# A change to a kernel

A Trainium2 kernel in raw Bass. Each change is traced through the code before it is run; then its result is given, and at the end why.

## The inputs

From the reference program:

~~~python
D_MODEL = 1024
BATCH = 1
SEQ = 2048
DEPTH = 1
D_MIX = D_MODEL
POOL_WINDOWS = (2, 4, 8, 16)
N_POOL_GROUPS = len(POOL_WINDOWS)
POOL_WIDTH = D_MIX // 4
POOL_GROUP = POOL_WIDTH // N_POOL_GROUPS
DIFF_WIDTH = D_MIX // 2
DIFF_HEAD_DIM = 64
DIFF_HEADS = DIFF_WIDTH // (2 * DIFF_HEAD_DIM)
SB_WIDTH = D_MIX - POOL_WIDTH - DIFF_WIDTH
SB_HEAD_DIM = 64
SB_HEADS = SB_WIDTH // SB_HEAD_DIM
D_IN = POOL_WIDTH + 3 * DIFF_WIDTH + 3 * SB_WIDTH
D_FF = -(-(8 * D_MODEL) // (3 * 256)) * 256
Q_BLOCK = 128
EPS = 1e-6
_first_inputs = first_inputs
_narrow_inputs = first_inputs
CHUNK = 128
MIX_WIDTH = D_MODEL
GMLP_WIDTH = MIX_WIDTH // 2
GMLP_GROUP_DIM = 128
N_GMLP_GROUPS = GMLP_WIDTH // GMLP_GROUP_DIM
RET_WIDTH = MIX_WIDTH - GMLP_WIDTH
RET_HEAD_DIM = 128
N_RET_HEADS = RET_WIDTH // RET_HEAD_DIM
ROPE_THETA = 10000.0
PROJ_SIZES = [GMLP_WIDTH, GMLP_WIDTH, GMLP_WIDTH, RET_WIDTH, RET_WIDTH, RET_WIDTH, RET_WIDTH]
PROJ_WIDTH = sum(PROJ_SIZES)
def setup_inputs(seed=0):
    out = dict(first_inputs(seed))
    for name, value in second_inputs(seed + 1).items():
        if name != "x":
            out[name + "_2"] = value
    return out
def setup_inputs(seed=0):
    import zlib
    import numpy as np
    out = dict(_drawn_inputs(seed))
    spreads = {}
    factors = {'lam_q1': 8.0, 'g_pre_2': 2.8, 'ret_gn_g_2': 2.67}
    for name, (base, spread) in spreads.items():
        noise = np.random.default_rng([zlib.crc32(name.encode()), seed]).standard_normal(out[name].shape)
        drawn = base * np.exp(spread * noise) if base else spread * noise
        out[name] = __import__('jax').numpy.asarray(drawn.astype(out[name].dtype))
    for name, factor in factors.items():
        out[name] = (out[name] * factor).astype(out[name].dtype)
    return out
~~~

## The kernel

This version passes the check below. Parts that the changes do not touch are left out, as marked.

~~~python
import itertools
import math
from collections import deque
from contextlib import ExitStack
import numpy as np
import concourse.bass as bass
from concourse import mybir
F32 = mybir.dt.float32
FR = mybir.dt.float32r
I32 = mybir.dt.int32
BF = mybir.dt.bfloat16
ACT = mybir.ActivationFunctionType
ALU = mybir.AluOpType
AX = mybir.AxisListType.X
S = 2048
# ... lines 16 to 22 left out
NG = 11
# ... lines 24 to 65 left out
    def inc(self, name, event, by=1):
        if name not in self.sems:
            self.sems[name] = self.ctx.enter_context(self.nc.semaphore(name))
        self.count[name] = self.count.get(name, 0) + by
        self.at[event] = (name, self.count[name])
        return self.sems[name], by
# ... lines 72 to 80 left out
        self.engine, self.sig, self.seen = engine, sig, {}
    def wait_ge(self, *event):
        if isinstance(self.engine, Counting):
            return
        name, value = self.sig.at[event]
        if self.seen.get(name, 0) < value:
            self.engine.wait_ge(self.sig.sems[name], value)
            self.seen[name] = value
class Ring:
    def __init__(self, n, held=()):
        self.held = [()] * n
# ... lines 92 to 94 left out
    def take(self, *freed):
        i = self.n % len(self.held)
        self.n += 1
        before, self.held[i] = self.held[i], freed
        return i, before
# ... lines 100 to 133 left out
def order_of_work():
    steps = []
    do = steps.append
# ... lines 137 to 142 left out
    def rstd(stream, key, n, c0, width, after, src="ss"):
        do(("rstd", key, n, c0, width, tuple(after), src, tuple(used_rstd[stream])))
        del used_rstd[stream][:]
    used_rstd = {"proj": [], "att": []}
    def projections():
        bank = Ring(4)
        staged = Ring(4)
        mm = {"n": 0}
        late = []
        puts = []
        def put_later(step):
            if puts:
                do(puts.pop(0))
            if step:
                puts.append(step)
        def after(us, *steps):
            chores.append((spent["proj"] + us, steps))
# ... lines 160 to 162 left out
        def flush(held=0):
            while late:
                late.pop(0)(held)
# ... lines 166 to 177 left out
            w = wt["used"]
            while wt["split"] < 2 * w + 2:
                split_half()
            wt["used"] += 1
            if ahead:
                split_half()
            return w
        def turn_round(rd, g, made, kind, free, evr=None, held=0, kps=range(4)):
# ... lines 186 to 192 stand in the diff
                do(("turn_x", rd, g, (2 * kp, 2 * kp + 1), b, before, made, kind, free, evs))
        def norm_scale(nm, c, g, engines, after=()):
            rstd("proj", (nm, c, g), 2, 2 * g, 1024, [("sq", nm, c, t) for t in (2 * g, 2 * g + 1)])
            for t in (2 * g, 2 * g + 1):
                do(("scale", nm, c, t, engines[t], (("rstd", nm, c, g),) + tuple(after)))
                used_rstd["proj"].append(("xs", nm, c, t))
        def scaled(nm, c, g):
            return tuple(("xs", nm, c, t) for t in (2 * g, 2 * g + 1))
        def f_block(w, rd, first, done):
            banks = []
            for f in range(2):
                u = unit()
                b, before = bank.take(done("frees", f, u, None))
                banks.append((u, b))
# ... lines 207 to 225 left out
        def t_block(ws, rd, dones, ahead=None, parts=(range(8),)):
            for g in range(2):
                if g:
                    flush()
                for w, done in zip(ws, dones):
                    u = unit()
                    b, before = bank.take(done("frees", g, u, None))
# ... lines 233 to 283 left out
        big_free = {0: (), 1: ()}
# ... lines 285 to 290 left out
        for c in range(NC):
# ... lines 292 to 346 left out
            big_free = {0: (("mm", us[0]),), 1: (("mm", us[1]),)}
# ... lines 348 to 354 left out
        rows_free = (("gps",),)
# ... lines 356 to 358 left out
        for c in range(NC):
            rd = ("y", c)
            if c == 0:
                turn_round(rd, 0, (("y", c, 0),), "y", big_free[0])
            late.append(lambda held, rd=rd, free=big_free[1]: turn_round(rd, 1, (("y", c, 1),), "y", free, None, held))
            rd2 = ("n2", c)
            def added(i):
                def done(what, g, u, b):
# ... lines 367 to 369 left out
                    if i == 3:
                        for t in (2 * g, 2 * g + 1):
                            do(("square", "n2", c, t, "xh", "xs", t, (("res", u), ("xp", rd, g, 7))))
                        norm_scale("n2", c, g, MIXED)
                        big_free[g] = (("mm", u),)
                return done
            yield from t_block([next_weights(False), next_weights(False)], rd, [added(0), added(1)])
            yield from t_block([next_weights(False), next_weights(False)], rd, [added(2), added(3)],
                               lambda kps: turn_round(rd2, 0, scaled("n2", c, 0), "n2", big_free[0], kps=kps))
            late.append(lambda held, free=big_free[1]: turn_round(rd2, 1, scaled("n2", c, 1), "n2", free, None, held))
            junk_last = gb_free
            at_free = [gb_free, gb_free]
            gates = {s: (("xp", rd2, 1, 7),) for s in range(4)}
            made = {}
            def fed(t, u):
                nonlocal junk_last
                free = tuple(e for h in gates.values() for e in h)
                do(("weigh_row", c, t, (("res", u),) + free))
                do(("square", "fin", c, t, "xh", "junk", t, (("res", u),) + junk_last))
                do(("square", "pre", c, t, "xs", "junk", 4 + t, (("yw", c, t), ("sq", "fin", c, t))))
                junk_last = (("sq", "pre", c, t),)
                if t % 2:
                    gg = t // 2
                    do(("rstd_pair", c, gg, tuple(used_rstd["proj"])))
                    used_rstd["proj"] = []
# ... lines 395 to 402 stand in the diff
                        ends = i == len(gs) - 1
                        for t in (2 * h, 2 * h + 1):
                            for n in range(2):
                                if i == 0:
                                    u = unit()
                                    banks.append((u,) + bank.take(("res", u)))
                                u, b, before = banks[2 * (t % 2) + n]
                                do(("gemm_d", u, w, t, n, b, before if i == 0 else (), made[g], g % 2, i == 0, ends))
                                if ends:
                                    do(("add_out", c, u, b, t, 512 * n, 512))
                                if ends and g == NG - 1 and 2 * t + n > 4:
                                    turn_first((2 * t + n - 5,))
                                yield 1.4
                            if ends and g == NG - 1 and h == 0:
                                fed(t, u)
                            if ends and t > 1 or len(gs) == 1 and t == 1:
                                split_half()
                        if h:
                            wslot[w % 2] = (("mm" if ends else "part", u),)
                            at_free[g % 2] = wslot[w % 2]
                            if not ends:
                                split_half()
                            elif g == NG - 1:
                                turn_first((3,))
                                for t in (2, 3):
                                    fed(t, banks[2 * (t % 2) + 1][0])
            def turn_first(kps):
                turn_round(("pre", c), 0, scaled("pre", c, 0), "pre", big_free[0], evr, kps=kps)
            evr = Ring(8)
            downs = []
            for kind, g in ffn_order():
                if kind == "g":
                    w = next_weights()
                    held = []
                    def done(what, f, u, b):
                        if what == "frees":
                            return ("sg", u)
                        held.append((u, b))
                        if f:
                            s = 2 * (g % 2)
                            do(("gate", c, held, s, gates[s] + gates[s + 1]))
                    yield from f_block(w, rd2, g == 0, done)
                elif kind == "u":
                    w = next_weights()
                    made[g] = ()
                    def done(what, f, u, b):
# ... lines 449 to 451 left out
                        do(("up", c, u, b, s, f, held[f][0], g % 2, at_free[g % 2]))
                        gates[s] = (("ah", u), ("al", u))
                        made[g] += (("ah", u), ("al", u))
                    yield from f_block(w, rd2, False, done)
                    if g == NG - 1:
                        big_free = {0: (("mm", mm["n"] - 1),), 1: (("mm", mm["n"] - 1),)}
                        do(("load_row", "final_norm_g", c, rows_free))
                else:
                    downs.append(g)
                    if g % 2 == 0:
# ... lines 462 to 476 stand in the diff
            turns, keys = Ring(1, all4.held[2:3]), Ring(1, all4.held[3:4])
            small_first = None
            yb_after = None
            ystores = []
            grow = Ring(2)
            pending = deque()
            tmp_after = ret_after = ()
# ... lines 484 to 487 left out
            def take_row(which, g, read):
                row, before = grow.take(read)
                do(("load_grow", which, c, g, row, before))
                return row
            def store(made, c0):
# ... lines 493 to 495 left out
                ystores.append(("yu", c, c0))
                stored.append(made)
            def gmlp_norm(p, gi, buf, tok):
                g = 2 * p + gi
                row = take_row("gmlp", g, ("gv", c, g))
                def norm():
                    do(("gmlp_stats", c, g, buf, tok))
                    rstd("proj", ("gm", c, g), 4, 4, 1.0, [("ag", "gmlp", c, g)], "mv")
                    do(("gmlp_norm", c, g, buf, row))
                    used_rstd["proj"].append(("gv", c, g))
                return norm
            def gmlp_mix(p, gi, buf):
                def mix():
                    b, before = turns.take(("gmx", c, 2 * p + gi))
                    do(("gmlp_mix", c, 2 * p + gi, buf, before))
                return mix
            def gmlp_out(p, gi, buf, gbuf, tok):
                def out():
                    do(("gmlp_out", c, 2 * p + gi, gi, buf, gbuf, tok, yb_after))
                    store(("gy", c, 2 * p + gi), 256 * p + 128 * gi)
                    pb_held[buf] = pb_held[gbuf] = (("gy", c, 2 * p + gi),)
# ... lines 517 to 534 left out
            def ret_steps(h, bufs, toks):
# ... lines 536 to 543 left out
                row = take_row("ret", h, ("rn", c, h))
# ... lines 545 to 556 left out
            def turn_y2(g, i, b, before):
                ks = ((0, 1), (4, 5), (6, 7), (2, 3))[i]
# ... lines 559 to 641 left out
            bank = Ring(4, bank.held + turns.held + keys.held)
# ... lines 643 to 668 left out
            rows_free = (("fy", c, 3),)
            pace[0] = 1.0
            gb_free = tuple(("out", c, t) for t in range(4)) + (("sq", "out", c, 3),)
    def attention():
# ... lines 673 to 703 left out
        def finish_head(c, j):
# ... lines 705 to 708 left out
            def scale():
# ... lines 710 to 715 left out
        def in_halves(n, fn, first=False):
# ... lines 717 to 826 left out
    proj, att = projections(), attention()
    spent = {"proj": 0.0, "att": 0.0, "paced": 0.0}
    pace = [1.0]
# ... lines 830 to 857 left out
        if start is None and kv_first and 0 in proj_done:
# ... lines 859 to 864 left out
def build(nc, I, const, out, scr):
    with ExitStack() as ctx:
# ... lines 867 to 869 left out
        XH = sbt("XH", 4096)
        XS = sbt("XS", 4096)
# ... lines 872 to 876 left out
        ROW = sbt("ROW", 1024)
# ... lines 878 to 890 left out
        PS = [ctx.enter_context(nc.psum_tensor(f"PS{i}", [128, 512], F32)) for i in range(8)]
        def smc(a, n):
            return SM[:, a:a + n]
        G1C, G2C, GPC = smc(0, 8), smc(8, 8), smc(16, 8)
        SHC, SCC = smc(24, 8), smc(32, 8)
# ... lines 896 to 898 left out
        SS, RV, RT = smc(64, 16), smc(80, 16), smc(96, 16)
        RSTD = smc(112, 16)
# ... lines 901 to 917 left out
        xh = XH[:, :].rearrange("p (t d) -> p t d", t=4)
        xs = XS[:, :].rearrange("p (t d) -> p t d", t=4)
# ... lines 920 to 939 left out
        QS, KS, VS, US, YS, GP, GWS = scr["QS"], scr["KS"], scr["VS"], scr["US"], scr["YS"], scr["GP"], scr["GWS"]
# ... lines 941 to 943 left out
        def ev(i):
            return GB[:, 2048 + 256 * i:2048 + 256 * i + 256]
# ... lines 946 to 997 left out
        inc, landed = sig.inc, sig.landed
        def tensor_program(pe):
# ... lines 1000 to 1004 left out
            def gemm_f(u, w, f, part, ks, b, before, rd):
# ... lines 1006 to 1010 left out
                for k in ks:
                    on.wait_ge("w_lo", 2 * w + k // 4)
                    for g in ((0, 1) if part is None else (part,)):
                        on.wait_ge("xh", rd, g, k)
                        on.wait_ge("xl", rd, g, k)
# ... lines 1016 to 1018 left out
            def gemm_t(u, w, g, v, ks, b, before, rd):
# ... lines 1020 to 1023 left out
                for k in ks:
                    on.wait_ge("w_lo", 2 * w + k // 4)
                    on.wait_ge("xh", rd, g, k)
                    on.wait_ge("xl", rd, g, k)
# ... lines 1028 to 1041 left out
            def turn_x(rd, g, ks, b, before, made, kind, free, evs):
# ... lines 1043 to 1045 left out
                for i, k in enumerate(ks):
                    for t in range(2):
                        if kind == "y2":
                            src = y2_tile(2 * g + t)[:, 128 * k:128 * k + 128]
                        elif kind == "y2g":
                            src = pbv(evs[k - 2])[:, 2 * g + t, 0:128]
                        else:
                            src = xs[:, 2 * g + t, 128 * k:128 * k + 128]
                        m = pe.transpose(PS[b][:, 256 * i + 128 * t:256 * i + 128 * t + 128], src, ident)
                m.then_inc(*inc("x_turned", ("xp", rd, g, ks[-1])))
# ... lines 1056 to 1074 left out
            def turn_p(x, r, w, p, made, bbefore):
# ... lines 1076 to 1078 left out
                src = probs(p)
# ... lines 1080 to 1082 left out
            def pv(c, x, r, j, qt, kb, w, s, vs, en, first, last, o_before):
# ... lines 1084 to 1089 left out
                hi, lo = turned(s)
# ... lines 1091 to 1115 left out
            def make_gw(g, b, before):
# ... lines 1117 to 1121 left out
            def gmlp_mix(c, g, B, before):
# ... lines 1123 to 1168 left out
        def scalar_program(act):
# ... lines 1170 to 1176 left out
            def split_w(n, slot_free):
                hi, _ = wf(n // 2)
# ... lines 1179 to 1182 left out
                act.activation(hi[:, 1024 * i:1024 * i + 1024], rawp(n), ACT.Copy).then_inc(*inc("w_hi", ("w_hi", n)))
            def square(nm, c, t, src, to, col, after):
                for e in after:
                    on.wait_ge(*e)
                dst = junk if to == "junk" else xs[:, t, :]
                if nm == "out" and t:
                    on.wait_ge("sq", nm, c, t - 1)
                act.activation(dst, {"xh": xh, "xs": xs, "o": og}[src][:, t, :], ACT.Square,
                               accum_out=SS[:, col:col + 1]).then_inc(*inc("squared", ("sq", nm, c, t)))
            def rstd_pair(c, g, used):
                v, r = pair(RV, g), pair(RSTD, g)
                on.wait_ge("var", "pre", c, g)
                for e in used:
                    on.wait_ge(*e)
                act.activation(r, v, ACT.Ln).then_inc(*inc("norm_log", ("lnv", "pre", c, g)))
                on.wait_ge("lnv", "pre", c, g)
                act.activation(r, r, ACT.Exp, scale=-0.5).then_inc(*inc("norm_log", ("y0", "pre", c, g)))
            def rstd(key, n, c0, width, after, src, used):
                v, r = RV[:, c0:c0 + n], RSTD[:, c0:c0 + n]
                on.wait_ge("var", *key)
                for e in used:
                    on.wait_ge(*e)
                act.activation(r, v, ACT.Ln).then_inc(*inc("norm_log", ("lnv",) + key))
                on.wait_ge("lnv", *key)
                act.activation(r, r, ACT.Exp, scale=-0.5).then_inc(*inc("norm_log", ("y0",) + key))
            def scale(nm, c, t, engine, after):
# ... lines 1209 to 1211 left out
                    on.wait_ge(*e)
                on.wait_ge("sq", nm, c, t)
                src, r = (xs, pre_col(t)) if nm == "pre" else (xh, RSTD[:, t:t + 1])
                act.activation(xs[:, t, :], src[:, t, :], ACT.Identity, scale=r).then_inc(*inc("scaled_a", ("xs", nm, c, t)))
            def turn_x(rd, g, ks, b, before, made, kind, free, evs):
                for e in free:
                    on.wait_ge(*e)
                for i, k in enumerate(ks):
# ... lines 1220 to 1227 stand in the diff
                            m = act.activation(hi, src, ACT.Copy)
                        else:
                            on.wait_ge("first")
                            if rd[0] != "n1":
                                on.wait_ge("const")
                            if kind == "y":
                                on.wait_ge("dgc")
                            m = act.activation(hi, src, ACT.Identity, scale=scale_col(kind, k))
                    m.then_inc(*inc("x_hi", ("xh", rd, g, k)))
            def store_qk(c, u, kind, b, s, sbefore, ft):
# ... lines 1238 to 1240 left out
                act.activation(stage(s)[0], PS[b][:, :], ACT.Identity,
                               scale=0.125 if kind == "q" else 1.0).then_inc(*inc("qkv_hi", ("qh", u)))
            def store_v(c, u, b, s, sbefore, ft, g):
# ... lines 1244 to 1246 left out
                act.activation(stage(s)[0], PS[b][:, :], ACT.Copy).then_inc(*inc("qkv_hi", ("qh", u)))
# ... lines 1248 to 1250 left out
            def put_qk(c, u, kind, s, ft):
                on.wait_ge("qh", u)
                on.wait_ge("ql", u)
                for a, src in enumerate(stage(s)):
                    for r in range(2):
                        rows = src[64 * r:64 * r + 64, :].bitcast(F32)
# ... lines 1257 to 1261 left out
            def put_v(c, u, s, ft, g):
                on.wait_ge("qh", u)
                on.wait_ge("ql", u)
                for a, src in enumerate(stage(s)):
                    for f in range(2):
                        view = src.rearrange("p (u n) -> p u n", u=2)[:, :, 128 * f:128 * f + 128]
                        act.dma_start(VS[ft + f, c, :, 2 * g:2 * g + 2, a, :], view.bitcast(F32)).then_inc(*landed(f"s_st{s}", ("qst", u)))
            def soft_exp(x, r, m, kb, w, b, s, before, m_after):
# ... lines 1270 to 1273 left out
                act.activation(probs(s)[:, 0:w], PS[4 + b][:, 0:w], ACT.Exp, bias=nm, accum_out=sm).then_inc(*inc("p_exp", ("ex", x, r)))
            def soft_factors(c, g, m, nk, x):
                nm, sm, f = [a.rearrange("p (r c) -> p r c", r=2)[:, :, 0:nk] for a in norm_cols(m, 0, 8)]
                on.wait_ge("gm", c, g)
                for r in range(2):
                    act.activation(f[:, r, :], nm[:, r, :], ACT.Exp, scale=-1.0,
                                   bias=SC2[:, 4 * m + r:4 * m + r + 1]).then_inc(*inc("p_factor", ("gf", c, g, r)))
            def split_p(x, r, w, s, sbefore):
# ... lines 1282 to 1284 left out
                act.activation(turned(s)[0][:, 0:w], PS[6][:, 0:w], ACT.Copy).then_inc(*inc("p_hi", ("th", x, r)))
            def sb_logs(x, r, w, b, a_, before):
# ... lines 1287 to 1292 left out
                act.activation(a, a, ACT.Exp, scale=-1.0).then_inc(*inc("sb_log", ("sex", x, r)))
                on.wait_ge("sex", x, r)
                act.activation(a, a, ACT.Ln, bias=1.0).then_inc(*inc("sb_log", ("sln", x, r)))
# ... lines 1296 to 1319 left out
            def up(c, u, b, s, f, gu, a, at_free):
# ... lines 1321 to 1323 left out
                act.activation(at[a][:, 0, f, :], gated(s), ACT.Copy).then_inc(*inc("act_hi", ("ah", u)))
# ... lines 1325 to 1329 left out
            def rotary_tables(c):
# ... lines 1331 to 1333 left out
                act.activation(cosf, cosf, ACT.Sin, scale=0.5).then_inc(*inc("sines", ("sn", c, 1)))
                act.preload_act_table_set(EXP_LN)
            def take_p(u, b, buf, g, after):
# ... lines 1337 to 1339 left out
                act.activation(pbv(buf)[:, 2 * g:2 * g + 2, :], two(b), ACT.Copy).then_inc(*inc("p_taken", ("pc", u)))
# ... lines 1341 to 1346 left out
            def ret_gate(c, h, B, made):
                gs = pbv(B)[:, :, 128:256]
                for e in made:
                    on.wait_ge(*e)
                act.activation(gs, gs, ACT.Silu).then_inc(*inc("mix_gate", ("rg", c, h)))
                act.preload_act_table_set(EXP_LN)
            def ret_turn(c, h, B, before, read):
# ... lines 1354 to 1356 left out
                act.activation(qT, PS[2][:, :], ACT.Copy).then_inc(*inc("ret_qk", ("rq", c, h)))
                act.activation(kT, PS[3][:, :], ACT.Copy).then_inc(*inc("ret_qk", ("rk", c, h)))
            def take_o(c, u, b, g, n0, after):
# ... lines 1360 to 1362 left out
                act.activation(og[:, 2 * g:2 * g + 2, n0:n0 + 256], two(b), ACT.Copy).then_inc(*inc("o_taken", ("oc", u)))
# ... lines 1364 to 1370 left out
        def vector_program(dve):
# ... lines 1372 to 1390 left out
            def rstd(key, n, c0, width, after, src, used):
# ... lines 1392 to 1394 left out
                s = MV.rearrange("p (c a) -> p c a", a=2)[:, :, 1] if src == "mv" else SS[:, c0:c0 + n]
                dve.tensor_scalar(v, s, 1.0 / width, EPS, ALU.mult, ALU.add).then_inc(*inc("norm_step", ("var",) + key))
                on.wait_ge("y0", *key)
                dve.tensor_tensor(t, r, r, ALU.mult).then_inc(*inc("norm_step", ("y1",) + key))
                on.wait_ge("y1", *key)
                dve.tensor_tensor(t, t, v, ALU.mult).then_inc(*inc("norm_step", ("y2",) + key))
                on.wait_ge("y2", *key)
                dve.tensor_scalar(t, t, -0.5, 1.5, ALU.mult, ALU.add).then_inc(*inc("norm_step", ("y3",) + key))
                on.wait_ge("y3", *key)
                dve.tensor_tensor(r, r, t, ALU.mult).then_inc(*inc("norm_step", ("rstd",) + key))
            def scale(nm, c, t, engine, after):
# ... lines 1406 to 1410 left out
                src, r = (xs, pre_col(t)) if nm == "pre" else (xh, RSTD[:, t:t + 1])
                dve.tensor_scalar(xs[:, t, :], src[:, t, :], r, None, ALU.mult).then_inc(*inc("scaled_v", ("xs", nm, c, t)))
            def weigh_row(c, t, after):
                for e in after:
                    on.wait_ge(*e)
                on.wait_ge("row", "final_norm_g", c)
                dve.tensor_tensor(xs[:, t, :], xh[:, t, :], ROW[:, :], ALU.mult).then_inc(*inc("row_weighed", ("yw", c, t)))
            def rstd_pair(c, g, used):
                key = ("pre", c, g)
                v, r, t_ = pair(RV, g), pair(RSTD, g), pair(RT, g)
                s1, s2 = SS[:, 2 * g:2 * g + 2], SS[:, 4 + 2 * g:6 + 2 * g]
                v1, v2 = RV[:, 2 * g:2 * g + 2], RV[:, 4 + 2 * g:6 + 2 * g]
                tv = RT[:, 4 + 2 * g:6 + 2 * g]
                on.wait_ge("sq", "pre", c, 2 * g + 1)
                dve.tensor_scalar(v1, s1, 1.0 / 1024, EPS, ALU.mult, ALU.add).then_inc(*inc("norm_step", ("v1",) + key))
                dve.tensor_scalar(tv, s2, 1.0 / 1024, None, ALU.mult).then_inc(*inc("norm_step", ("v2",) + key))
                on.wait_ge("v2", *key)
                dve.scalar_tensor_tensor(v2, v1, EPS, tv, ALU.mult, ALU.add).then_inc(*inc("norm_step", ("var",) + key))
                on.wait_ge("y0", *key)
                dve.tensor_tensor(t_, r, r, ALU.mult).then_inc(*inc("norm_step", ("y1",) + key))
                on.wait_ge("y1", *key)
                dve.tensor_tensor(t_, t_, v, ALU.mult).then_inc(*inc("norm_step", ("y2",) + key))
                on.wait_ge("y2", *key)
# ... lines 1434 to 1439 stand in the diff
                if kind == "pre":
                    on.wait_ge("xp", rd, g, ks[-1])
                    on.wait_ge("mod")
                    for i, k in enumerate(ks):
                        for e in evs[i][1]:
                            on.wait_ge(*e)
                        dve.tensor_scalar(ev(evs[i][0]), PS[b][:, 256 * i:256 * i + 256], GPC[:, k:k + 1], SHC[:, k:k + 1], ALU.mult,
                                          ALU.add).then_inc(*inc("x_out", ("xe", rd, g, k)))
                    on.wait_ge("xh", rd, g, ks[1])
                    on.wait_ge("xe", rd, g, ks[1])
                    dve.tensor_tensor(los[1], ev(evs[1][0]), his[1], ALU.subtract).then_inc(*inc("x_lo", ("xl", rd, g, ks[1])))
                    return
                on.wait_ge("xh", rd, g, ks[-1])
                for i, k in enumerate(ks):
                    src = PS[b][:, 256 * i:256 * i + 256]
                    if kind in ("y2", "y2g"):
                        m = dve.tensor_tensor(los[i], src, his[i], ALU.subtract)
                    else:
                        m = dve.scalar_tensor_tensor(los[i], src, scale_col(kind, k), his[i], ALU.mult, ALU.subtract)
                    m.then_inc(*inc("x_lo", ("xl", rd, g, k)))
# ... lines 1460 to 1464 left out
            def store_qk(c, u, kind, b, s, sbefore, ft):
                hi, lo = stage(s)
                on.wait_ge("qh", u)
                dve.scalar_tensor_tensor(lo, PS[b][:, :], 0.125 if kind == "q" else 1.0, hi.bitcast(F32), ALU.mult,
                                         ALU.subtract).then_inc(*inc("qkv_lo", ("ql", u)))
            def store_v(c, u, b, s, sbefore, ft, g):
                hi, lo = stage(s)
                on.wait_ge("qh", u)
                dve.tensor_tensor(lo, PS[b][:, :], hi.bitcast(F32), ALU.subtract).then_inc(*inc("qkv_lo", ("ql", u)))
            def pool_load(c, u_stored, free):
                for e in free:
                    on.wait_ge(*e)
                dve.memset(pw, 0.0).then_inc(*inc("pool_step", ("pwz", c)))
            def pool_sums(c, f):
# ... lines 1479 to 1482 left out
                    src, n, w = ua, 0, 1
                    on.wait_ge("ul", c, 1)
                    while w < hi_w:
# ... lines 1486 to 1492 left out
                        src = dst
# ... lines 1494 to 1544 left out
            def split_p(x, r, w, s, sbefore):
                hi, lo = [a[:, 0:w] for a in turned(s)]
                on.wait_ge("th", x, r)
                dve.tensor_tensor(lo, PS[6][:, 0:w], hi.bitcast(F32), ALU.subtract).then_inc(*inc("p_lo", ("tl", x, r)))
            def take_out(c, x, r, j, qt, en, O_before):
                parts = 128 // en
                dst = outs_of(j)[:, 128 * qt:128 * qt + 128].rearrange("p (r e) -> p r e", r=parts)
                src = PS[7][:, 0:256].rearrange("p (r a e) -> p r a e", r=parts, a=2)
# ... lines 1553 to 1555 left out
                dve.tensor_copy(dst, src[:, :, 0, :]).then_inc(*inc("o_step", ("o1", c, j, qt)))
                on.wait_ge("o1", c, j, qt)
                dve.tensor_tensor(dst, src[:, :, 1, :], dst, ALU.add).then_inc(*inc("o_step", ("o2", c, j, qt)))
# ... lines 1559 to 1585 left out
            def add_out(c, u, b, t, n0, n=256):
# ... lines 1587 to 1592 left out
                else:
                    dst = xh[:, t, n0:n0 + n]
# ... lines 1595 to 1600 left out
            def make_gw(g, b, before):
# ... lines 1602 to 1610 left out
                    dve.tensor_scalar(acc, a, CC[:, 0:1], None, ALU.mult).then_inc(*inc("ada_step", ("ada", g, n)))
                else:
                    on.wait_ge("ada", g - 1, n)
                    dve.scalar_tensor_tensor(acc, a, CC[:, g:g + 1], acc, ALU.mult, ALU.add).then_inc(*inc("ada_step", ("ada", g, n)))
            def ada_cols(b, before):
                on.wait_ge("modm")
                dve.tensor_copy(MODC, PS[b][:, 0:16]).then_inc(*inc("ada_step", ("modc",)))
                on.wait_ge("modc")
                dve.tensor_tensor(SHC, SHC, MODC[:, 0:8], ALU.add).then_inc(*inc("ada_step", ("shc",)))
                dve.tensor_tensor(SCC, SCC, MODC[:, 8:16], ALU.add).then_inc(*inc("ada_step", ("scc0",)))
                on.wait_ge("scc0")
                dve.tensor_scalar_add(SCC, SCC, 1.0).then_inc(*inc("ada_step", ("scc1",)))
                on.wait_ge("scc1")
                dve.tensor_tensor(GPC, GPC, SCC, ALU.mult).then_inc(*inc("ada_step", ("mod",)))
            def ada_rows(bb):
                dve.memset(ONEM, 1.0).then_inc(*inc("ada_step", ("onem",)))
                for n, (b, _) in enumerate(bb):
                    ns = slice(512 * n, 512 * n + 512)
                    on.wait_ge("gpm", n)
                    on.wait_ge("rbl")
                    dve.tensor_tensor(ROW[:, ns], PS[b][:, :], ADA[0][:, ns], ALU.add).then_inc(*inc("ada_step", ("gpa", n)))
                    on.wait_ge("gpa", n)
# ... lines 1633 to 1644 stand in the diff
                    on.wait_ge(*e)
                dve.tensor_copy(POSF, posi).then_inc(*inc("rot_step", ("an", c, "p")))
                on.wait_ge("an", c, "p")
                for t in range(4):
                    dve.tensor_scalar(cos[:, t, :], invf, POSF[:, t:t + 1], None, ALU.mult).then_inc(*inc("rot_step", ("an", c, t)))
                on.wait_ge("an", c, 3)
                magic = 12582912.0
                dve.tensor_scalar(sinf, cosf, 1.0 / (2 * math.pi), magic, ALU.mult, ALU.add).then_inc(*inc("rot_step", ("an", c, 8)))
# ... lines 1653 to 1673 left out
            def gmlp_stats(c, g, B, made):
                stats4("gmlp", c, g, lambda i: pbv(B)[:, i, 128:256], made)
            def ret_stats(c, h, bufs):
                stats4("ret", c, h, lambda i: pbv(bufs[0])[:, i, 0:128], (("rc", c, h),))
            def gmlp_norm(c, g, B, row):
                on.wait_ge("rstd", "gm", c, g)
                on.wait_ge("grow", "gmlp", c, g)
                for i in range(4):
                    v = pbv(B)[:, i, 128:256]
                    dve.tensor_scalar(v, v, MV[:, 2 * i:2 * i + 1], RSTD[:, 4 + i:5 + i], ALU.subtract,
# ... lines 1684 to 1686 left out
                dve.tensor_tensor(v, v, grow(row), ALU.mult).then_inc(*inc("mix_step", ("gv", c, g)))
            def gmlp_mix(c, g, B, before):
# ... lines 1689 to 1752 left out
            def ret_norm(c, h, bufs, row, yb_after):
                A, B = pbv(bufs[0]), pbv(bufs[1])
                on.wait_ge("rstd", "rt", c, h)
                on.wait_ge("grow", "ret", c, h)
                for i in range(4):
                    v = A[:, i, 0:128]
                    dve.tensor_scalar(v, v, MV[:, 2 * i:2 * i + 1], RSTD[:, 4 + i:5 + i], ALU.subtract,
                                      ALU.mult).then_inc(*inc("mix_step", ("rn0", c, h)))
                on.wait_ge("rn0", c, h)
                dve.tensor_tensor(A[:, :, 0:128], A[:, :, 0:128], grow(row), ALU.mult).then_inc(*inc("mix_step", ("rn", c, h)))
# ... lines 1763 to 1767 left out
            def finish(c, t, g):
                on.wait_ge("rstd", "out", c, g)
                on.wait_ge("row", "gp", c)
                on.wait_ge("sq", "out", c, t)
                dve.scalar_tensor_tensor(og[:, t, :], og[:, t, :], RSTD[:, t:t + 1], ROW[:, :], ALU.mult,
                                         ALU.mult).then_inc(*inc("out_normed", ("fy", c, t)))
                on.wait_ge("fy", c, t)
                dve.tensor_tensor(og[:, t, :], og[:, t, :], xh[:, t, :], ALU.add).then_inc(*inc("out_added", ("fz", c, t)))
            mine = dict(start=start, constants=constants, rstd=rstd, scale=scale, turn_x=turn_x, store_u=store_u, store_qk=store_qk,
# ... lines 1777 to 1783 stand in the diff
                    mine[kind](*a)
        def gpsimd_program(pool):
            on = Waits(pool, sig)
            def split_w(n, slot_free):
                hi, lo = [a[:, 1024 * (n % 2):1024 * (n % 2) + 1024] for a in wf(n // 2)]
                on.wait_ge("w_hi", n)
                pool.tensor_tensor(lo, rawp(n), hi.bitcast(F32), ALU.subtract).then_inc(*inc("w_lo", ("w_lo", n)))
            def turn_x(rd, g, ks, b, before, made, kind, free, evs):
                if kind != "pre":
                    return
# ... lines 1794 to 1799 stand in the diff
                on.wait_ge("g5", c, g)
                p1 = probs(p[0])[:, 0:w]
                pool.tensor_scalar(p1, p1, MX[:, q:q + 1], 1.0, ALU.mult, ALU.mult).then_inc(*inc("p_weighted", ("pw", x)))
            def head_scale(c, j):
                n = 4 if j < 4 else 8
                v = outs_of(j).rearrange("p (n e) -> p n e", n=n)
                on.wait_ge("rstd", "hd", c, j)
                pool.tensor_tensor(v, v, RSTD[:, 8:8 + n].rearrange("p (n a) -> p n a", a=1).broadcast_to([128, n, 512 // n]),
                                   ALU.mult).then_inc(*inc("head_normed", ("fm", c, j)))
            def up(c, u, b, s, f, gu, a, at_free):
                hi, lo = at[a][:, 0, f, :], at[a][:, 1, f, :]
                on.wait_ge("ah", u)
                pool.tensor_tensor(lo, gated(s), hi.bitcast(F32), ALU.subtract).then_inc(*inc("act_lo", ("al", u)))
# ... lines 1813 to 1821 left out
        def sync_program(sp):
# ... lines 1823 to 1830 left out
            def load_constants():
# ... lines 1832 to 1835 left out
                for d, s in ((G2C, col(I["norm2_g"][0, :])), (GPC, col(I["g_pre_2"][0, :])),
                             (SHC, col(I["b_ada_2"][0, 0:1024])), (SCC, col(I["b_ada_2"][0, 1024:2048])), (CC, col(I["c_2"][0, :])),
# ... lines 1838 to 1849 left out
            def load_x(use, c, t, after):
                for e in after:
                    on.wait_ge(*e)
                sp.dma_start(xh[:, t, :], x_v[:, 4 * c + t, :]).then_inc(*landed(f"s_x{t}", ("x", use, c, t)))
# ... lines 1854 to 1905 left out
            def load_y(c, g, after):
# ... lines 1907 to 1909 left out
                sp.dma_start(xs[:, 2 * g:2 * g + 2, :], ys_v[:, rows, :]).then_inc(*landed(f"s_yl{g}", ("y", c, g)))
# ... lines 1911 to 1915 left out
            def ada_rows(bb):
# ... lines 1917 to 1921 left out
                sp.dma_start(GP[0:1, :], ROW[0:1, :]).then_inc(*landed("s_gp", ("gps",)))
            def load_row(which, c, after):
                for e in after:
                    on.wait_ge(*e)
                src = GP[0:1, :] if which == "gp" else I[which].rearrange("(a d) -> a d", a=1)
                sp.dma_start(ROW[:, :], src.broadcast_to([128, 1024])).then_inc(*landed("s_row", ("row", which, c)))
# ... lines 1928 to 1940 left out
            def make_gw(g, b, before):
                on.wait_ge("gwm", g)
                sp.dma_start(GWS[:, g, :], gwmade).then_inc(*landed("s_gws", ("gws", g)))
            def load_grow(tag, c, g, row, before):
                for e in before:
                    on.wait_ge(*e)
                src = I["gmlp_ln_g_2" if tag == "gmlp" else "ret_gn_g_2"][0:1, 128 * g:128 * g + 128]
                sp.dma_start(GROW[:, 128 * row:128 * row + 128], src.broadcast_to([128, 128])).then_inc(*landed(f"s_gr{row}", ("grow", tag, c, g)))
# ... lines 1949 to 2013 left out
~~~

## The check

Each version is built for the chip and then run in the instruction-level simulator with its race detector on. The run must end, and the outputs must be finite and agree with the reference within bounds. A version can fail by a data race, a semaphore race, a deadlock, NaN or inf, wrong values, a read of memory that it has not written, or a refusal by the build. The simulator fills memory that was never written with NaN and refuses most reads of bytes that still belong to an earlier tile.

## Change 1, to the kernel above

~~~diff
--- before.py
+++ after.py
@@ -186,7 +186,8 @@
             for kp in kps:
                 if kp == 2:
                     bank.skip(held)
-                b, before = bank.take(("xh", rd, g, 2 * kp + 1), ("xl", rd, g, 2 * kp), ("xl", rd, g, 2 * kp + 1))
+                b, before = bank.take(("xh", rd, g, 2 * kp + 1), *((("xe", rd, g, 2 * kp + 1),) if evr else
+                                                                   (("xl", rd, g, 2 * kp), ("xl", rd, g, 2 * kp + 1))))
                 evs = None
                 if evr:
                     evs = [evr.take(("xh", rd, g, k), ("xl", rd, g, k)) for k in (2 * kp, 2 * kp + 1)]
@@ -395,8 +396,11 @@
                     for s in (t - 1, t):
                         do(("scale", "pre", c, s, MIXED[s], (("rstd", "pre", c, gg),)))
                         used_rstd["proj"].append(("xs", "pre", c, s))
+                    do(("ratio", c, gg))
             def d_blocks(gs):
                 ws = [next_weights(len(gs) == 1) for _ in gs]
+                if gs[-1] == NG - 1:
+                    pace[0] = 0.4
                 for h in range(2):
                     banks = []
                     for i, (g, w) in enumerate(zip(gs, ws)):
@@ -462,15 +466,17 @@
                         yield from d_blocks(downs)
                         downs = []
             at_last = at_free[0]
-            pace[0] = 0.8
             rd = ("pre", c)
-            late.append(lambda held, rd=rd, free=big_free[1], evr=evr: turn_round(rd, 1, scaled("pre", c, 1), "pre", free, evr, held))
-            for t in range(4):
-                do(("final_norm", c, t))
-                used_rstd["proj"].append(("fn", c, t))
-            rows_free = (("fn", c, 3),)
+            def turn_rest(held, free=big_free[1]):
+                turn_round(("pre", c), 1, scaled("pre", c, 1), "pre", free, evr, held)
+                for t in range(4):
+                    do(("final_norm", c, t))
+                    used_rstd["proj"].append(("fn", c, t))
+                pace[0] = 0.8
+            late.append(turn_rest)
+            rows_free = (("yw", c, 3),)
             do(("load_tables", c, at_last + gb_free + junk_last))
-            pb_held = [(("xp", rd, 0, 7),)] * 2 + [(("xp", rd, 1, 7),)] * 2
+            pb_held = [(("xp", rd, t // 2, 7), ("fn", c, t)) for t in range(4)]
             pbn = 0
             all4 = bank
             bank = Ring(2, all4.held[0:2])
@@ -1220,8 +1226,9 @@
                     hi = bigh[:, k, 256 * g:256 * g + 256]
                     src = PS[b][:, 256 * i:256 * i + 256]
                     if kind == "pre":
-                        on.wait_ge("xe", rd, g, k)
-                        m = act.activation(hi, ev(evs[i][0]), ACT.Copy)
+                        on.wait_ge("xp", rd, g, ks[-1])
+                        on.wait_ge("mod")
+                        m = act.activation(hi, src, ACT.Identity, scale=GPC[:, k:k + 1], bias=SHC[:, k:k + 1])
                     else:
                         on.wait_ge("xp", rd, g, ks[-1])
                         if kind in ("y2", "y2g"):
@@ -1434,6 +1441,14 @@
                 dve.tensor_scalar(t_, t_, -0.5, 1.5, ALU.mult, ALU.add).then_inc(*inc("norm_step", ("y3",) + key))
                 on.wait_ge("y3", *key)
                 dve.tensor_tensor(r, r, t_, ALU.mult).then_inc(*inc("norm_step", ("rstd",) + key))
+            def ratio(c, g):
+                key = ("pre", c, g)
+                t1, r1 = RT[:, 2 * g:2 * g + 2], RSTD[:, 2 * g:2 * g + 2]
+                v2, r2 = RV[:, 4 + 2 * g:6 + 2 * g], RSTD[:, 4 + 2 * g:6 + 2 * g]
+                on.wait_ge("rstd", *key)
+                dve.tensor_tensor(t1, v2, r2, ALU.mult).then_inc(*inc("norm_step", ("rt1",) + key))
+                on.wait_ge("rt1", *key)
+                dve.tensor_tensor(t1, t1, r1, ALU.mult).then_inc(*inc("norm_step", ("ratio", c, g)))
             def turn_x(rd, g, ks, b, before, made, kind, free, evs):
                 los = [bigl[:, k, 256 * g:256 * g + 256] for k in ks]
                 his = [bigh[:, k, 256 * g:256 * g + 256].bitcast(F32) for k in ks]
@@ -1633,12 +1648,10 @@
                     on.wait_ge("rgl")
                     dve.tensor_tensor(ROW[:, ns], ROW[:, ns], ADA[1][:, ns], ALU.mult).then_inc(*inc("ada_step", ("gp", n)))
             def final_norm(c, t):
-                on.wait_ge("rstd", "pre", c, t // 2)
-                on.wait_ge("row", "final_norm_g", c)
+                on.wait_ge("ratio", c, t // 2)
+                on.wait_ge("xs", "pre", c, t)
                 on.wait_ge("sq", "fin", c, t)
-                on.wait_ge("yw", c, t)
-                dve.scalar_tensor_tensor(xh[:, t, :], xh[:, t, :], RSTD[:, t:t + 1], ROW[:, :], ALU.mult,
-                                         ALU.mult).then_inc(*inc("final_normed", ("fn", c, t)))
+                dve.tensor_scalar(xh[:, t, :], xs[:, t, :], RT[:, t:t + 1], None, ALU.mult).then_inc(*inc("final_normed", ("fn", c, t)))
             def angles(c, free):
                 on.wait_ge("r2l", c)
                 for e in free:
@@ -1777,7 +1790,7 @@
                         store_v=store_v, pool_load=pool_load, pool_sums=pool_sums, pool_mix=pool_mix, soft_max=soft_max, soft_factors=soft_factors,
                         soft_finish=soft_finish, combine=combine, split_p=split_p, take_out=take_out, sb_scan=sb_scan, add_out=add_out, up=up, ada=ada,
                         ada_cols=ada_cols, ada_rows=ada_rows, final_norm=final_norm, angles=angles, rotary_tables=rotary_tables,
-                        make_gw=make_gw, weigh_row=weigh_row, rstd_pair=rstd_pair, gmlp_stats=gmlp_stats, ret_stats=ret_stats, gmlp_norm=gmlp_norm, gmlp_mix=gmlp_mix,
+                        make_gw=make_gw, weigh_row=weigh_row, ratio=ratio, rstd_pair=rstd_pair, gmlp_stats=gmlp_stats, ret_stats=ret_stats, gmlp_norm=gmlp_norm, gmlp_mix=gmlp_mix,
                         gmlp_out=gmlp_out, gmlp_end=gmlp_end, rotate=rotate, ret_scores=ret_scores, ret_out=ret_out, ret_norm=ret_norm, finish=finish)
             for kind, *a in steps:
                 if kind in mine:
@@ -1794,6 +1807,7 @@
                 k = ks[0]
                 hi, lo = bigh[:, k, 256 * g:256 * g + 256], bigl[:, k, 256 * g:256 * g + 256]
                 on.wait_ge("xh", rd, g, k)
+                on.wait_ge("xe", rd, g, k)
                 pool.tensor_tensor(lo, ev(evs[0][0]), hi.bitcast(F32), ALU.subtract).then_inc(*inc("x_lo_p", ("xl", rd, g, k)))
             def weigh_p(x, c, g, m, kb, w, p):
                 q = 8 * m + kb
~~~

### Trace

1. The hunks in order.
 - `turn_round`: with `evr`, a turn bank is freed by `xh` and `xe` of the odd k, no longer by `xl`.
 - After the `scale` steps of each token pair a new step `("ratio", c, gg)` is issued. In `d_blocks`, `pace[0]` becomes 0.4 for the last group.
 - The late turn of `("pre", c)` half 1 is now `turn_rest`. It also issues the four `final_norm` steps, which earlier were issued at once. `rows_free` becomes `("yw", c, 3)`. `pb_held` gains `("fn", c, t)` for every buffer.
 - Scalar `turn_x`, kind "pre": reads `PS[b]` with scale GPC and bias SHC instead of reading `ev`.
 - Vector: new `ratio` (RT, RV, RSTD, semaphore `norm_step`). `final_norm` now reads `xs` and `RT` and writes `xh`. The table `mine` gains `ratio`.
 - Pool `turn_x`: an added wait on `xe`.

2. Is the ratio the right number? `rstd_pair` makes v1 = s1/1024 + EPS and v2 = EPS*v1 + s2/1024, with r1 and r2 their inverse roots. `weigh_row` puts x*w in `xs`. The "pre" scale uses `pre_col(t)`, whose definition is left out. The algebra asks for r2, since 1/sqrt(s2/(1024*v1) + EPS) * r1 = r2. Then x*w*r1 = xs*r1/r2 = xs*v2*r2*r1, because v2*r2 = 1/r2. `ratio` computes exactly `v2*r2`, then `* r1`. The value closes.

3. Columns: for g=0, `t1` is RT[:, 0:2]; for g=1 it is RT[:, 2:4]. `tv` and `pair(RT, 1)` for g=1 touch 2, 3, 6 and 7, by the slices shown, so the results in 0 and 1 survive. The gmlp `rstd` uses c0=4, n=4, so columns 0 to 3 survive it as well. `final_norm` reads `RT[:, t:t + 1]` with t // 2 as the ratio key, which matches `("ratio", c, g)`.

4. Vector read-after-write inside `ratio`: the skill page "VectorE: DVE Perf Modes" says that the DRAIN does not make a same-engine read-after-write safe. Here `wait_ge("rstd", *key)` precedes the first multiply, `wait_ge("rt1", *key)` the second, and `wait_ge("ratio", ...)` the use in `final_norm`. Closed. Could the scalar engine overwrite RSTD[4:8] for "gm" while `ratio` reads it? It waits on `("var", "gm", ...)`, a later count of the same `norm_step` semaphore, which stands above both ratio increments. Closed.

5. `final_norm` overwrites `xh[:, t, :]`. Its readers are the "fin" square, covered by `wait_ge("sq", "fin", c, t)`, and `weigh_row`. The chain from `yw` to `sq pre` to `xs` orders the latter before the new `wait_ge("xs", "pre", c, t)`. ROW is last read by `weigh_row`, so `rows_free` on `("yw", c, 3)` covers it.

6. The turn: the scalar engine waits for `xp` and `mod` and writes `hi` straight from PSUM. The vector engine waits for the same two and writes `ev`. The low part is `ev - hi`: pool waits on `xh` and `xe` of k0, vector on both of k1. The bank's next writer waits for `xh` and `xe` of the odd k; the even ones are earlier counts on `x_hi` and `x_out`. `ev` slots are still freed by `xh` and `xl`. The data order closes.

7. Do both engines read one bank at the same time? Scalar `src = PS[b][:, 256 * i:...]` and vector `PS[b][:, 256 * i:...]` are the same bank, all quadrants, and the removed `wait_ge("xe", ...)` was what kept them apart for each k. The skill page "PSUM — Partial Sum Buffer" says that read against read on one bank and quadrant also raises the collision error on the chip. Nothing orders the two. Whether the race detector reports a pair of reads is not shown, so this remains a possible B.

8. `turn_rest` closes over `c` and `evr`. It is flushed before the loop rebinds them, provided that the next block flushes. `t_block` does so with `if g: flush()`. Semantics as before.

9. New holders of the mix buffers. `pbv(buf)` has four tokens by 256 columns, 1024 elements, which is a quarter of XS; the old holders `xp rd 0` for buffers 0 and 1 and `xp rd 1` for 2 and 3 fit buffer t = xs row t. As data protection, `("fn", c, t)` is right: `final_norm` now reads that row. Does it leave a schedule that can run?

10. Trace the first trip. `pbn = 0`, `bank = Ring(2, ...)`. `late` holds `turn_rest`. A `t_block` runs g=0 first, without flush: for each weight it takes a unit and a bank, multiplies, and hands the result to `done`. For a mix projection the result goes through `take_p(u, b, buf, g, after)`, which writes `pbv(buf)[:, 2 * g:2 * g + 2, :]`. With g=0 and buf 0 it must wait for `pb_held[0]`, now `("xp", rd, 0, 7)` and `("fn", c, 0)`. The scheduling lines that issue it (559 to 641) and the body of its waits are left out; the token-half argument and the printed ACT copy fix its shape.

11. Who produces `("fn", c, 0)`? Vector `final_norm(c, 0)`, now issued inside `turn_rest`, after `turn_round(("pre", c), 1, ...)`, which is flushed only at g=1. Before that step the vector queue holds `turn_x` for half 1 with `on.wait_ge("xh", rd, g, ks[1])`. That `xh` is written by the scalar engine's `turn_x`, which stands after the g=0 `take_p` in the scalar queue. The scalar engine waits for `fn`, and `fn` waits for the scalar engine: a cycle.

12. Could a deferred `take_p` break it? The ring has two banks. The g=0 units of two weights take both, and the turn of half 1 then takes one whose `before` is the evacuation of such a unit. PE `turn_x` would wait for that `pc`, which waits for `fn(c, 0)`, which waits for the turn. The cycle closes through the bank as well. Before the change, `fn` was no holder and `xp rd 0` was already produced by `turn_first`, so buffers 0 and 1 were writable in the g=0 half.

13. The cycle would vanish only if the first projection after the turn did not fill buffers 0 or 1 in its g=0 half. The old split of `pb_held`, rd 0 for the first two and rd 1 for the others, is what that g=0 use needs; no printed line shows another order.

14. Weighing: numbers, columns, RSTD reuse and the low parts hold. The double read of a bank is possible as B, but depends on what the detector reports. The cycle between the scalar `take_p`, `fn` and the half-1 turn does not depend on timing if the first block is a mix block, and it stops the run in the first chunk. The forecast is a deadlock, with the omitted projection lines as the main doubt.

Verdict before the run: it deadlocks (chance of passing: 30 in 100).

### Result

The version failed with a data race.

~~~text
PsumBankConflict: PSUM bank conflict (core 0): Activation READ(PS2) and the earlier DVE READ(PS2) both use PSUM bank 2, partitions 0-31, and nothing orders them: the earlier instruction is DVE instruction #1340 and engine Activation is only synchronized with DVE instructions through #1337.
Prior Instruction I-37196 : DVE TensorScalarPtr out=[dt.float32@GB_set+2304:[[4608, 128], [1, 256]]] in=[dt.float32@PS2_set+256:[[512, 128], [1, 256]], dt.float32@SM_set+17:[[592, 128], [1, 1]], dt.float32@SM_set+25:[[592, 128], [1, 1]]] op0=AluOpType.mult reverse0=False op1=AluOpType.add reverse1=False apply_transpose=False is_tensor_scalar_addr=False is_scalar_tensor_tensor=False is_tensor_tensor_scan=False negate_second_output=False  update:S[x_out]++1
Current Instruction I-29573 : ACT Activation wait:S[ada_step]>=29 out=[dt.float32r@BIG_set:[[8192, 128], [1, 256]]] in=[dt.float32@PS2_set:[[512, 128], [1, 256]], dt.float32@SM_set+24:[[592, 128], [1, 1]], dt.float32@SM_set+16:[[592, 128], [1, 1]], 0] func=ActivationFunctionType.Identity  update:S[x_hi]++1
~~~

## Trying a fix

Step 7 found this: Activation's `hi` read of PS2 is unordered against DVE #1340, the `xe` read at PS2+256; Activation knows DVE only through #1337. Activation must wait for the pair's last `xe`, `ks[-1]`, which covers both DVE reads.

~~~diff
--- before.py
+++ after.py
@@ -1229,4 +1229,5 @@
                         on.wait_ge("xp", rd, g, ks[-1])
                         on.wait_ge("mod")
+                        on.wait_ge("xe", rd, g, ks[-1])
                         m = act.activation(hi, src, ACT.Identity, scale=GPC[:, k:k + 1], bias=SHC[:, k:k + 1])
                     else:
~~~

Vector issues both `xe` reads before it waits for this pair's `xh`, so the added wait closes no cycle, and the next bank writer already waits for `xh` and `xe` of the odd k. The message concerns half 0, the start of BIG, so the run had not tested the deadlock of steps 10 to 12 over `("fn", c, t)` in `pb_held`. That remains the main risk. Chance of passing: 62 in 100.

The patched version deadlocked.

~~~text
DeadlockException: Deadlock detected!
simulate(): machine quiescent with 18 timeline(s) still parked — deadlock:
  core 0 I-29620: parked on SemWait { wait: SyncWait { sync_type: semaphore, id: 155, ant_name: Some("final_normed"), wait_mode: sem_ge_imm, wait_value: Some(1), wait_reg: None }, receive_overhead_ns: 8 }
  core 0 I-29622: parked on DeviceAcquire { device: Engine { engine: Activation, component: WAIT_STAGE }, role: OTHER, parts: DeviceParts { mask: 65535, mode: 0 } }
  core 0 I-37282: parked on SemWait { wait: SyncWait { sync_type: semaphore, id: 123, ant_name: Some("p_hi"), wait_mode: sem_ge_imm, wait_value: Some(100), wait_reg: None }, receive_overhead_ns: 7 }
  core 0 I-37284: parked on DeviceAcquire { device: Engine { engine: DVE, component: WAIT_STAGE }, role: OTHER, parts: DeviceParts { mask: 65535, mode: 0 } }
[cut]
~~~

### A second try, on top of the first

The PSUM conflict is gone; the deadlock that it hid, named in steps 10 to 12, now shows. I-29620 waits for `final_normed` at 1, the first `("fn", c, t)`. The next parked entries are I-37282, waiting for `p_hi` at 100, and I-37284, waiting for the DVE stage. The rest is cut. `p_hi` is raised by Activation's `split_p` and awaited by DVE's, so Activation likely waits for `fn` in a mix-buffer write, ahead of that `split_p`, while DVE waits in `split_p` ahead of `final_norm`. The change put `("fn", c, t)` into `pb_held` but issued `final_norm` only in `turn_rest`, behind the first units of the next block. The holder protects rows of `xs` and must stay; its producer should be issued before any buffer write that waits for it. Issuing the four steps ahead of `late.append(turn_rest)` supplies that.

~~~diff
--- before.py
+++ after.py
@@ -470,8 +470,8 @@
             def turn_rest(held, free=big_free[1]):
                 turn_round(("pre", c), 1, scaled("pre", c, 1), "pre", free, evr, held)
-                for t in range(4):
-                    do(("final_norm", c, t))
-                    used_rstd["proj"].append(("fn", c, t))
                 pace[0] = 0.8
+            for t in range(4):
+                do(("final_norm", c, t))
+                used_rstd["proj"].append(("fn", c, t))
             late.append(turn_rest)
             rows_free = (("yw", c, 3),)
~~~

`final_norm` waits for `ratio`, `xs` and `sq fin`, all issued by `fed` before this point, so its wait looks only backwards in the order of work, and so does a buffer write's wait for `fn`. The half-1 turn reads `xs`, which `final_norm` does not write. Columns 0 to 3 of RT outlive the norms shown between `ratio` and `final_norm`. The remaining risks are a left-out user of RT or `xs` and a fault later in the run. Chance of passing: 84 in 100.

The patched version passed the check.

The run confirms both patches together, though not on a chip. The first was also run alone: the conflict was no longer reported, and the run deadlocked. The second was not run alone. They cure both faults. Given up are overlapping reads of one bank and `final_norm` after the half-1 turn. Pool's added `xe` wait is now redundant. Try 2 errs in "The next parked entries are I-37282": I-29622 comes first, parked on Activation's WAIT_STAGE. Its buffer-write wait guesses at left-out lines.

## Why change 1 failed

Two rules decide the case. The Trainium skill's PSUM page says that two engines on one bank and quadrant collide, reads against reads included. Before the change Activation copied `ev` from SBUF, so Vector was the only reader. On a chip the same would threaten whenever the two reads overlap in time.

The second rule: in-order queues stay free of a cycle when each awaited event is produced by an earlier step. Before the change no `fn` stood among the holders that `pb_held` started with.

The trace in hindsight. Step 7 found the first fault, then discounted it: "Whether the race detector reports a pair of reads is not shown, so this remains a possible B." The page cited in that step counts two reads as a collision, and the detector reports such a pair. It also misread the removed wait: before the change Activation read `ev`, not PSUM, so the wait ordered `ev` data.

The deadlock forecast in step 14 was real, but second. `turn_first` issues the half-0 turn before `turn_rest` is reached, so the conflict stops the run first. The first try removed it, and the run then parked on `final_normed`.

Steps 10 and 11 named the right event, and the parked entries fit Activation as the engine that waits for it. That the waiting instruction is `take_p` rests on left-out lines. Step 11 put Vector's stop at the half-1 `xh`; the message names `p_hi`, the attention stream's `split_p`, which the trace did not consider. The patched version issues `final_norm` before `turn_rest` is queued and passes, which bears out the late producer.

To carry over. When a change gives an engine a new access to a PSUM bank that another engine also accesses, look for an order between the two by bank and quadrant, even for two reads of disjoint columns. Rank such a printed, unordered pair first, but keep a suspected cycle open: when a step is issued later and also becomes a holder of a buffer, check that nothing which it waits for, directly or through the queues, stands behind a writer that waits for it.
